# A change to a kernel

A Trainium2 kernel in raw Bass. Each change is traced through the code before it is run; then its result is given, and at the end why.

## The inputs

From the reference program:

~~~python
D_MODEL = 1024
BATCH = 1
SEQ = 512
DEPTH = 2
RET_HEADS = 4
RET_QK_DIM = 128
RET_V_DIM = 256
RET_QK_W = RET_HEADS * RET_QK_DIM
RET_V_W = RET_HEADS * RET_V_DIM
RET_CHUNK = 128
ROPE_BASE = 10000.0
POOL_WINDOWS = (2, 4, 8, 16)
POOL_GROUPS = 4
POOL_GROUP_DIM = D_MODEL // 8
POOL_W = POOL_GROUPS * POOL_GROUP_DIM
N_BRANCH = 2
IN_W = 2 * RET_QK_W + 2 * RET_V_W + POOL_W + N_BRANCH * D_MODEL
IN_SPLITS = (RET_QK_W, 2 * RET_QK_W, 2 * RET_QK_W + RET_V_W, 2 * RET_QK_W + 2 * RET_V_W,
             2 * RET_QK_W + 2 * RET_V_W + POOL_W, 2 * RET_QK_W + 2 * RET_V_W + POOL_W + D_MODEL)
N_EXPERTS = 16
N_GROUPS = 4
EXPERTS_PER_GROUP = N_EXPERTS // N_GROUPS
TOP_K = 2
D_EXPERT = D_MODEL // 2
MOE_BLOCK = 256
EPS = 1e-6
kernel_name = "hybrid_retention_pool_grouped_moe_adaln"
_drawn_inputs = setup_inputs
def setup_inputs(seed: int = 0) -> dict:
    key = jax.random.key(seed)
    ks = jax.random.split(key, 20)
    f32 = jnp.float32
    nrm = lambda k, shape, sc: jax.random.normal(k, shape, f32) * sc
    return {
        "x": nrm(ks[0], (BATCH, SEQ, D_MODEL), 1.0),
        "c": nrm(ks[1], (BATCH, D_MODEL), 1.0),
        "w_ada": nrm(ks[2], (DEPTH, D_MODEL, 6 * D_MODEL), 0.5 * D_MODEL ** -0.5),
        "b_ada": nrm(ks[3], (DEPTH, 6 * D_MODEL), 0.02),
        "norm1_g": 1.0 + nrm(ks[4], (DEPTH, D_MODEL), 0.02),
        "norm2_g": 1.0 + nrm(ks[5], (DEPTH, D_MODEL), 0.02),
        "w_in": nrm(ks[6], (DEPTH, D_MODEL, IN_W), D_MODEL ** -0.5),
        "w_ret_o": nrm(ks[7], (DEPTH, RET_V_W, D_MODEL), RET_V_W ** -0.5),
        "pool_w": nrm(ks[8], (DEPTH, POOL_GROUPS, POOL_GROUP_DIM, POOL_GROUP_DIM), POOL_GROUP_DIM ** -0.5),
        "pool_scale": 1.0 + nrm(ks[9], (DEPTH, POOL_W), 0.1),
        "w_pool_o": nrm(ks[10], (DEPTH, POOL_W, D_MODEL), POOL_W ** -0.5),
        "w_out": nrm(ks[11], (DEPTH, D_MODEL, D_MODEL), D_MODEL ** -0.5),
        "w_router": nrm(ks[12], (D_MODEL, N_EXPERTS), D_MODEL ** -0.5),
        "b_router": nrm(ks[13], (N_EXPERTS,), 0.01),
        "w_e_gate": nrm(ks[14], (DEPTH, N_EXPERTS, D_MODEL, D_EXPERT), D_MODEL ** -0.5),
        "w_e_up": nrm(ks[15], (DEPTH, N_EXPERTS, D_MODEL, D_EXPERT), D_MODEL ** -0.5),
        "w_e_down": nrm(ks[16], (DEPTH, N_EXPERTS, D_EXPERT, D_MODEL), D_EXPERT ** -0.5),
        "final_g": 1.0 + nrm(ks[17], (D_MODEL,), 0.02),
    }
def setup_inputs(seed=0):
    import zlib
    import numpy as np
    out = dict(_drawn_inputs(seed))
    spreads = {}
    factors = {}
    for name, (base, spread) in spreads.items():
        noise = np.random.default_rng([zlib.crc32(name.encode()), seed]).standard_normal(out[name].shape)
        drawn = base * np.exp(spread * noise) if base else spread * noise
        out[name] = __import__('jax').numpy.asarray(drawn.astype(out[name].dtype))
    for name, factor in factors.items():
        out[name] = (out[name] * factor).astype(out[name].dtype)
    return out
~~~

## The kernel

This version passes the check below. Parts that the changes do not touch are left out, as marked.

~~~python
from contextlib import ExitStack
import numpy as np
import concourse.bass as bass
from concourse import mybir
F32 = mybir.dt.float32
F32R = mybir.dt.float32r
I32 = mybir.dt.int32
ALU = mybir.AluOpType
ACT = mybir.ActivationFunctionType
AX = mybir.AxisListType.X
P = 128
D = 1024
T = 512
DEPTH = 2
NT = T // P
HEADS = 4
DK = 128
DV = 256
WINDOWS = (2, 4, 8, 16)
NE = 16
NG = 4
EPS = 1e-6
CAP = 128
# ... lines 24 to 31 stand in the diff
LAST = {g: FIRST[g] + n - 1 for g, n in GROUPS}
NGROUP = len(GROUPS)
MIX = sum(n for _, n in GROUPS)
EXP = 12
PROD = MIX + EXP * NE
NADA = 12
ADA_PIECES = 4
RAW_SLOTS = 8
W_SLOTS = 4
PRE = 4 * ADA_PIECES
RAW_MIX = MIX + NADA * ADA_PIECES
RAW = RAW_MIX + EXP * NE
# ... lines 44 to 66 stand in the diff
               ("diag0", 64), ("off", 64), ("xi", 4), ("vscale", 4), ("slotid", 8), ("rev16", 16), ("rev4", 4),
               ("ecap", 16), ("blockid", NOV), ("eid", 16), ("eps", 1), ("wr", 8 * NE), ("br", NE)]
# ... lines 69 to 108 left out
def rotary_tables():
    freqs = np.float32(10000.0) ** (-np.arange(0, DK, 2, dtype=np.float32) / np.float32(DK))
    ang = (np.arange(T, dtype=np.float32)[:, None] * freqs[None, :]).astype(np.float32).astype(np.float64)
    cos, sin = np.cos(ang), np.sin(ang)
    both = np.stack([np.concatenate([cos, cos], 1), np.concatenate([-sin, sin], 1)])
    return np.ascontiguousarray(both.reshape(2, NT, P, DK).transpose(2, 0, 1, 3).astype(np.float32))
def build(nc, w, x_in, c_in, consts, rotary, ada_rows, pool_w, pool_scale, final_g, out):
    mod = nc.dram_tensor("mod_rows", (DEPTH * NADA, 512), F32, kind="Internal").ap()
    x_state = nc.dram_tensor("x_state", (P, NT * D), F32, kind="Internal").ap()
# ... lines 118 to 121 left out
    with ExitStack() as ctx:
        def sem(name):
            return ctx.enter_context(nc.semaphore(name))
# ... lines 125 to 131 left out
        raw = sb("raw", [P, RAW_SLOTS, 1024], F32, region(32))
        w_hi = sb("w_hi", [P, W_SLOTS, 1024], F32R, region(16))
        w_lo = sb("w_lo", [P, W_SLOTS, 1024], F32R, region(16))
        hT_hi = sb("hT_hi", [P, 8, T], F32R, region(16))
        hT_lo = sb("hT_lo", [P, 8, T], F32R, region(16))
        hT = sb("hT", [P, 8, T], F32, at - 32 * 1024)
        ahead = sb("ahead", [P, AHEAD, 1024], F32, at - 32 * 1024)
        A = region(32)
        q_rot = sb("q_rot", [P, NT, 512], F32, A)
        k_rot = sb("k_rot", [P, NT, 512], F32, A + 8192)
        qT = sb("qT", [P, HEADS, T], F32, A + 16384)
        kT = sb("kT", [P, HEADS, T], F32, A + 24576)
        yT_hi = sb("yT_hi", [P, 8, T], F32R, A)
        yT_lo = sb("yT_lo", [P, 8, T], F32R, A + 16384)
# ... lines 146 to 161 left out
        B = region(16)
        y = sb("y", [P, NT, D], F32, B)
        ypT_hi = sb("ypT_hi", [P, 4, T], F32R, B)
        ypT_lo = sb("ypT_lo", [P, 4, T], F32R, B + 8192)
# ... lines 166 to 168 left out
        C = region(16)
        x = sb("x", [P, NT, D], F32, C)
        rope = sb("rope", [P, 2, NT, DK], F32, C)
        u = sb("u", [P, NT, 512], F32, C)
        mixT = sb("mixT", [P, 4, T], F32, C + 8192)
        merged = sb("merged", [P, 2, NT, 512], F32, C)
# ... lines 175 to 185 left out
        ada_acc = sb("ada_acc", [P, 2, 512], F32, region(4))
        ada_add = sb("ada_add", [1, 2, 512], F32, region(4))
        ada_row = sb("ada_row", [1, 512], F32, region(2))
        tmp = sb("tmp", [P, 2, 512], F32, region(4))
# ... lines 190 to 192 left out
        pw = sb("pw", [P, 4, P], F32, region(2))
# ... lines 194 to 200 left out
        pscale = small("pscale", 4)
        cond = small("cond", 8)
# ... lines 203 to 246 left out
        ps = ctx.enter_context(nc.psum_tensor("ps", [P, 8, 512], F32))
        ident = k("ident")
        landed = [sem(f"raw_landed{s}") for s in range(RAW_SLOTS)]
        ahead_landed = [sem(f"ahead_landed{i}") for i in range(2)]
        raw_used = sem("raw_used")
# ... lines 252 to 254 left out
        acc_free = sem("acc_free")
        unit_ready = sem("unit_ready")
        unit_hi = sem("unit_hi")
        unit_free = sem("unit_free")
# ... lines 259 to 262 left out
        first_mac = sem("first_mac")
        first_sum = sem("first_sum")
        first_copied = sem("first_copied")
        c_landed = sem("c_landed")
        consts_landed = sem("consts_landed")
        cond_sig = sem("cond_sig")
# ... lines 269 to 274 stand in the diff
        kv_used = sem("kv_used")
        state_ready = sem("state_ready")
# ... lines 277 to 280 left out
        gated = sem("gated")
        merged_add = sem("merged_add")
        x_added = sem("x_added")
        x_final = sem("x_final")
        ada_mac = sem("ada_mac")
        ada_sum = sem("ada_sum")
        ada_row_ready = sem("ada_row_ready")
# ... lines 288 to 294 stand in the diff
        gate_landed = sem("gate_landed")
        row_stored = [sem(f"row_stored{i}") for i in range(2)]
# ... lines 297 to 325 left out
        def land_value(l, r):
            return l * LANDS + 16 * ((PRE + r) // RAW_SLOTS + 1)
# ... lines 328 to 331 left out
        def acc_value(l, g, t):
            return l * (4 * NGROUP) + (4 * g + t + 1 + 4)
        def unit_value(l, name, n):
            return l * NUNIT + (UNIT0[name] + n + 1)
        OV_STEPS = 22
        def apart(eng):
            eng.sem_inc(steps, 1)
# ... lines 339 to 382 left out
        def _(act):
# ... lines 384 to 416 left out
            def second_norm_copy(l, t):
                for j in range(2):
                    n = 2 * t + j
                    act.wait_ge(unit_ready, unit_value(l, "h2", n))
                    act.activation(hT[:, 4 * j:4 * j + 4, t * P:(t + 1) * P],
                                   ps[:, 4 + (UNIT0["h2"] + n) % 2].rearrange("p (a b) -> p a b", a=4),
                                   ACT.Copy).then_inc(unit_free, 1)
            def unit_hi_half(l, name, n, dst, scale=1.0):
                act.wait_ge(unit_ready, unit_value(l, name, n))
# ... lines 426 to 437 stand in the diff
            def retention_head(l, h):
                for n in range(3):
                    i = 3 * h + n
                    act.wait_ge(kv_used, l * 12 + (i + 1 + 2))
                    act.activation(state[:, n], kv_sum[:, n], ACT.Copy, scale=GAMMA_C[h]).then_inc(state_ready, 1)
# ... lines 443 to 453 left out
            def acc_wait(l, g, t):
                if t < 3:
                    act.wait_ge(acc_ready, l * (3 * NGROUP) + (3 * g + t + 1))
                else:
                    act.wait_ge(w_used, w_done(l, LAST[NAMES[g]]))
# ... lines 459 to 465 stand in the diff
                            h = 2 * half + j
                            last = act.activation(y[:, t, h * DV:(h + 1) * DV], ps[:, t, j * DV:(j + 1) * DV],
                                                  ACT.Copy, scale=k("vscale")[:, h:h + 1])
                        last.then_inc(acc_free, 1)
# ... lines 470 to 475 stand in the diff
                        acc_wait(l, g, t)
                        act.wait_ge(gated, l * 8 + (4 * int(name[1]) + t + 1))
                        act.activation(tmp[:, t % 2], ps[:, t], ACT.Sigmoid).then_inc(gate_sig, 1)
                    elif name in ("ap0", "ap1"):
                        acc_wait(l, g, t)
                        act.activation(merged[:, int(name[2]), t], ps[:, t], ACT.Sigmoid).then_inc(acc_free, 1)
                    elif name in ("ar0", "ar1"):
                        acc_wait(l, g, t)
                        if name == "ar1":
                            act.wait_ge(merged_add, l * 8 + (t + 1))
                        act.activation(sig_ret[:, t], ps[:, t], ACT.Sigmoid).then_inc(acc_free, 1)
            def misc(l, name):
                if name == "u":
                    retention_pair(l, 0)
# ... lines 490 to 503 stand in the diff
                odd = e % 2
                last = e == NE - 1
                def hi_e(n):
                    r = e * EXP + n
                    if RAW_SLOTS <= r < RAW_SLOTS + AHEAD:
                        act.wait_ge(ahead_landed[(r - RAW_SLOTS) // 4], l * 16 + 16)
                    else:
                        turn = (PRE + RAW_MIX + r) // RAW_SLOTS + (1 if r < RAW_SLOTS else 0)
                        act.wait_ge(landed[r % RAW_SLOTS], l * LANDS + 16 * turn)
# ... lines 513 to 556 left out
            for t in range(1, NT):
                norm_hi(0, "h1", t)
            for l in range(DEPTH):
                if l:
                    for t in range(NT):
                        act.wait_ge(x_final, l * NT + (t + 1))
                        row_deviations(t)
                        if t >= 1:
# ... lines 565 to 574 stand in the diff
                    act.wait_ge(x_added, l * 8 + (t + 1))
                    first_half_squares(t)
# ... lines 577 to 617 left out
        def _(v):
# ... lines 619 to 623 left out
            v.sem_inc(y_read, 2)
            v.sem_inc(gated, 2)
# ... lines 626 to 628 left out
            v.tensor_tensor(cond[:], cond[:], cond_raw[:], ALU.mult)
            v.drain()
            v.tensor_copy(cond_wide[:], cond[:].unsqueeze(2).broadcast_to([P, 8, P])).then_inc(cond_ready, 1)
            def lo(l, q, r):
# ... lines 633 to 652 stand in the diff
                one = v.tensor_tensor(ada_row[:], ps[0:1, 7], ada_add[:, 0], ALU.add)
                if scale:
                    v.drain()
# ... lines 656 to 662 stand in the diff
                cols = slice(512 * half, 512 * half + 512)
                v.scalar_tensor_tensor(scale_row[:, cols], ps[:, 2 + half], 1.0, scale_row[:, cols], ALU.add, ALU.mult)
            v.drain()
            v.wait_ge(x_landed, 16 * NT)
            v.sem_inc(x_final, NT)
# ... lines 668 to 671 left out
            def norm_tile(l, which, name, t):
# ... lines 673 to 679 left out
                if which == 1 and t == NT - 1:
                    for half in range(2):
                        cols = slice(512 * half, 512 * half + 512)
# ... lines 683 to 694 left out
            def unit_lo_half(l, name, n, dst_hi, dst_lo, t, j):
                bank = 4 + (UNIT0[name] + n) % 2
                v.wait_ge(unit_hi, l * NSPLIT + (SPLIT0[name] + n + 1))
                where = (slice(None), slice(4 * j, 4 * j + 4), slice(t * P, (t + 1) * P))
                v.tensor_tensor(dst_lo[where], ps[:, bank].rearrange("p (a b) -> p a b", a=4), dst_hi[where],
                                ALU.subtract).then_inc(unit_free, 1)
            def acc_wait(l, g, t):
                if t < 3:
                    v.wait_ge(acc_ready, l * (3 * NGROUP) + (3 * g + t + 1))
                else:
                    v.wait_ge(w_used, w_done(l, LAST[NAMES[g]]))
# ... lines 706 to 727 stand in the diff
                        v.tensor_tensor(tmp[:, t % 2], tmp[:, t % 2], ps[:, t], ALU.mult).then_inc(acc_free, 1)
                        v.drain()
                        for j in range(2):
                            h = 2 * pair + j
                            yh = y[:, t, h * DV:(h + 1) * DV]
                            one = v.scalar_tensor_tensor(yh, yh, y_rs[:, 4 * h + t:4 * h + t + 1],
                                                         tmp[:, t % 2, j * DV:(j + 1) * DV], ALU.mult, ALU.mult)
# ... lines 735 to 753 stand in the diff
                v.tensor_tensor(tmp[:, t % 2], ps[:, t], gate_row[:, cols], ALU.mult).then_inc(acc_free, 1)
                v.drain()
                v.tensor_tensor(x[:, t, cols], x[:, t, cols], tmp[:, t % 2], ALU.add).then_inc(x_added, 1)
            def retention_pair(l, h0):
                def mask(h):
                    v.wait_ge(score_ready, l * HEADS + (h + 1))
                    v.tensor_tensor(scores[:, h % 2].rearrange("p (n c) -> p n c", n=NT),
                                    ps[:, 4 + h % 2].rearrange("p (n c) -> p n c", n=NT),
                                    k("causal").unsqueeze(1).broadcast_to([P, NT, P]), ALU.mult).then_inc(score_masked, 1)
                def kv(h):
                    for n in range(3):
# ... lines 765 to 770 left out
                        else:
                            src = ps[:, 6, DV:2 * DV] if n == 1 else ps[:, 0, 0:DV]
# ... lines 773 to 787 left out
                y_tiles(h0 + 1, 1, 1)
            def head_scales(l, pair):
# ... lines 790 to 804 stand in the diff
                        v.tensor_copy(mixT[:, g], ps[:, 4 + (UNIT0["mix"] + g) % 2]).then_inc(unit_free, 1)
# ... lines 806 to 836 stand in the diff
                pr4 = probs[:].rearrange("p (s e) -> p s e", e=4)
                rt3 = rt[:].rearrange("p (t e) -> p t e", e=NE)
# ... lines 839 to 1023 left out
            for l in range(DEPTH):
                if l == 0:
                    norm_tile(0, 0, "h1", 0)
# ... lines 1027 to 1031 left out
                        norm_tile(0, 0, "h1", t)
# ... lines 1033 to 1035 left out
                else:
                    for t in range(NT + 2):
                        if t < NT:
                            combine(l - 1, t)
                        if 1 <= t <= NT:
                            norm_tile(l, 0, "h1", t - 1)
# ... lines 1042 to 1055 stand in the diff
                    norm_tile(l, 1, "h2", t)
                route_tokens(l)
# ... lines 1058 to 1105 left out
        def _(pe):
            pe.sem_inc(w_used, W_SLOTS)
            pe.sem_inc(xgT_ready, 2)
            def three_passes(dst, a_hi, a_lo, b_hi, b_lo, start, stop):
                pe.matmul(dst, a_lo, b_hi, start=start, stop=False)
                pe.matmul(dst, a_hi, b_lo, start=False, stop=False)
                return pe.matmul(dst, a_hi, b_hi, start=False, stop=stop)
            def product(l, g, j, t):
                name, n = GROUPS[g]
                left_hi, left_lo = {"P": (ypT_hi, ypT_lo), "R": (yT_hi, yT_lo)}.get(name[0], (hT_hi, hT_lo))
                q = FIRST[name] + j
                s = q % W_SLOTS
                if t == 0:
                    pe.wait_ge(raw_used, raw_value(l, RAW_OF_W[q]))
                if j == 0:
# ... lines 1121 to 1130 stand in the diff
                    mm.then_inc(w_used, 1)
            def group(l, g):
                name, n = GROUPS[g]
# ... lines 1134 to 1155 stand in the diff
                        norm_transposes(l, 0, "h1", t + 1)
                    if g == NGROUP - 1 and t >= 2 and j == 2:
                        norm_transposes(l, 1, "h2", t - 2)
                    product(l, g, j, t)
            def unit(l, name, n):
                pe.wait_ge(unit_free, l * NUNIT + (UNIT0[name] + n + 1))
                return ps[:, 4 + (UNIT0[name] + n) % 2]
            def units_done(l, name):
                n = UNITS[name]
                pe.wait_ge(unit_free, l * NUNIT + (UNIT0[name] + n + 2))
            def transposes(l, name, n, src):
                bank = unit(l, name, n)
                for i in range(4):
                    one = pe.transpose(bank[:, i * P:(i + 1) * P], src[:, i * P:(i + 1) * P], ident)
                one.then_inc(unit_ready, 1)
# ... lines 1171 to 1187 left out
            def retention_pair(l, h0):
                def score(h):
                    for n in range(NT):
                        cols = slice(n * P, (n + 1) * P)
# ... lines 1192 to 1201 left out
                def y_tiles(h, part, bank):
                    if part == 0:
                        pe.wait_ge(score_masked, l * HEADS + (h + 1))
                    for n in (2 * part, 2 * part + 1):
                        dst = ps[:, bank, DV * (n % 2):DV * (n % 2) + DV]
# ... lines 1207 to 1224 left out
            def ada_reduce(a_all, slot):
                pe.wait_ge(ada_mac, a_all + 1)
                if not isinstance(a_all, int) or a_all:
# ... lines 1228 to 1240 stand in the diff
                        bank = unit(l, "mix", g)
                        for t in range(NT):
                            src = u[:, t, g * P:(g + 1) * P]
                            if t == 0:
                                pe.matmul(bank[:, 0:16], src, k("diag0")[:, 16 * g:16 * g + 16], start=True, stop=True)
                                one = pe.matmul(bank[:, 16:P], src, k("diag")[:, g * P + 16:(g + 1) * P], start=True, stop=True)
                            else:
                                pe.matmul(bank[:, t * P:(t + 1) * P], src, k("diag")[:, g * P:(g + 1) * P],
                                          start=True, stop=False)
                                one = pe.matmul(bank[:, t * P:t * P + 16], u[:, t - 1, g * P:(g + 1) * P],
                                                k("off")[:, 16 * g:16 * g + 16], start=False, stop=True)
# ... lines 1252 to 1267 stand in the diff
                    for i in range(4):
                        c = (4 * j + i) * P
                        one = pe.transpose(ps[:, 4 + j, i * P:(i + 1) * P], xg[e % XG_SLOTS][:, c:c + P], ident)
                    one.then_inc(xgT_ready, 1)
            def expert(l, e):
                E = l * NE + e
                q0 = l * PROD + e * EXP
                r0 = l * RAW + e * EXP
                odd = e % 2
                last = e == NE - 1
                def halves_ready(n):
                    pe.wait_ge(raw_used, r0 + (PRE + RAW_MIX + n + 1 + RAW_SLOTS))
                def gate_up(n):
# ... lines 1281 to 1284 left out
                    for i in range(2):
                        a = slice((2 * j + i) * P, (2 * j + i + 1) * P)
                        b = slice(512 * i, 512 * i + 512)
                        mm = three_passes(ps[:, half], xgT_hi[:, odd, a], xgT_lo[:, odd, a], w_hi[:, n % W_SLOTS, b],
                                          w_lo[:, n % W_SLOTS, b], j == 0 and i == 0, j == 3 and i == 1)
                    mm.then_inc(w_used, 1)
                def down(n):
# ... lines 1292 to 1297 left out
                    for i in range(2):
# ... lines 1299 to 1302 left out
                        mm = three_passes(ps[:, 2 + i], hidT_hi[:, a], hidT_lo[:, a], w_hi[:, n % W_SLOTS, b],
# ... lines 1304 to 1322 left out
            def first_column(a):
                for j in range(ADA_PIECES):
                    pe.wait_ge(landed[j], 16 * (a // 2 + 1))
                    for i in range(2):
                        mm = pe.matmul(ps[:, a], cond_wide[:, 2 * j + i], raw[:, j, 512 * i:512 * i + 512],
# ... lines 1328 to 1347 left out
            for l in range(DEPTH):
                pe.wait_ge(y_copied, l * NE + 1)
                norm_transposes(l, 0, "h1", 0)
                for t in range(NT):
                    pe.wait_ge(unit_free, unit_value(l, "h1", 2 * t + 1) + 2)
                    group_tile(l, 0, t)
# ... lines 1354 to 1361 stand in the diff
                router(l, 0)
                norm_transposes(l, 1, "h2", 2)
                router(l, 1)
                router(l, 2)
                norm_transposes(l, 1, "h2", 3)
# ... lines 1367 to 1420 left out
        def _(pool):
# ... lines 1422 to 1428 left out
            def broadcast_rows(dst, first, semaphore):
                src = mod[bass.ds(first, 2)].rearrange("a n -> (a n)").unsqueeze(0).broadcast_to([P, D])
# ... lines 1431 to 1443 left out
            for l in range(DEPTH):
# ... lines 1445 to 1453 left out
                for a in range(NADA):
# ... lines 1455 to 1460 left out
                    if a == 1:
                        for p in range(2):
                            pool.wait_ge(mod_stored[p], l * 96 + 16)
                        apart(pool)
                        broadcast_rows(gate_row, l * NADA, gate_landed)
                    if a == 5:
                        for p in range(2):
                            pool.wait_ge(mod_stored[p], l * 96 + 48)
# ... lines 1469 to 1477 stand in the diff
                    pool.dma_start(h_tiles[t], h_nat[:, t % 2].unsqueeze(1).broadcast_to([P, 2, D])).then_inc(row_stored[t % 2], 16)
                pool.wait_ge(x_added, l * 8 + 8)
                for p in range(2):
                    pool.wait_ge(mod_stored[p], l * 96 + 96)
                apart(pool)
                broadcast_rows(gate_row, l * NADA + 6, gate_landed)
# ... lines 1484 to 1599 left out
~~~

## The check

Each version is built for the chip and then run in the instruction-level simulator with its race detector on. The run must end, and the outputs must be finite and agree with the reference within bounds. A version can fail by a data race, a semaphore race, a deadlock, NaN or inf, wrong values, a read of memory that it has not written, or a refusal by the build. The simulator fills memory that was never written with NaN and refuses most reads of bytes that still belong to an earlier tile.

## Change 1, to the kernel above

~~~diff
--- before.py
+++ after.py
@@ -24,8 +24,8 @@
 LEVELS = T // CAP
 XG_SLOTS = 4
 NOV = 2 * T // CAP - 1
-GROUPS = [("q", 4), ("k", 4), ("v0", 4), ("v1", 4), ("u", 4), ("g0", 4), ("g1", 4), ("ap0", 4), ("P0", 2),
-          ("ap1", 4), ("P1", 2), ("ar0", 4), ("R0", 4), ("ar1", 4), ("R1", 4), ("O0", 4), ("O1", 4)]
+GROUPS = [("q", 4), ("k", 4), ("v0", 4), ("v1", 4), ("u", 4), ("g0", 4), ("g1", 4), ("ap0", 4), ("ar0", 4),
+          ("P0", 2), ("R0", 4), ("ap1", 4), ("P1", 2), ("ar1", 4), ("R1", 4), ("O0", 4), ("O1", 4)]
 NAMES = [g for g, _ in GROUPS]
 W_IN_COLUMN = {"q": 0, "k": 1, "v0": 2, "v1": 3, "g0": 4, "g1": 5, "u": 6, "ar0": 7, "ar1": 8, "ap0": 9, "ap1": 10}
 FIRST = {g: sum(n for _, n in GROUPS[:i]) for i, (g, _) in enumerate(GROUPS)}
@@ -44,23 +44,35 @@
 PIECES = PRE + DEPTH * RAW
 AHEAD = 8
 LANDS = 16 * (RAW - AHEAD) // RAW_SLOTS
+def piece_at(q):
+    g = next(i for i, name in enumerate(NAMES) if q <= LAST[name])
+    return g, q - FIRST[NAMES[g]]
+def ada_pieces_at(q):
+    g, j = piece_at(q)
+    if not 1 <= g <= NADA:
+        return []
+    n = ADA_PIECES // GROUPS[g][1]
+    return [(g - 1, n * j + i) for i in range(n)]
 def layer_stream():
     out = [("w", q) for q in range(W_SLOTS)]
     for q in range(MIX):
-        ends = [i for i, g in enumerate(NAMES) if LAST[g] == q]
-        if ends and ends[0] < NADA:
-            out += [("ada", ends[0], j) for j in range(ADA_PIECES)]
+        out += [("ada", a, j) for a, j in ada_pieces_at(q)]
         if q + W_SLOTS < MIX:
             out.append(("w", q + W_SLOTS))
     return out
 STREAM = layer_stream()
 RAW_OF_W = {s[1]: r for r, s in enumerate(STREAM) if s[0] == "w"}
 RAW_OF_ADA = {s[1:]: r for r, s in enumerate(STREAM) if s[0] == "ada"}
-UNIT_LIST = [("h1", 8), ("q", 4), ("k", 4), ("mix", 4), ("y", 8), ("pw", 4), ("m0", 4), ("m1", 4), ("h2", 8)]
+UNIT_LIST = [("h1", 8), ("q", 4), ("k", 4), ("mix", 4), ("y", 8), ("pw", 4), ("h2", 8)]
 UNITS = dict(UNIT_LIST)
 UNIT0 = {name: sum(n for _, n in UNIT_LIST[:i]) for i, (name, _) in enumerate(UNIT_LIST)}
 NUNIT = sum(UNITS.values())
 SPLIT_LIST = [u for u in UNIT_LIST if u[0] not in ("q", "k", "mix", "h2")]
+Y_UNITS = {"ap0": {2: (0, 1), 3: (2, 3)}, "ar0": {0: (4, 5), 1: (6, 7)}}
+PW_UNITS = {2: (0, 1), 3: (2, 3)}
+Y_AT = {("ap0", 2, 0): 0, ("ap0", 2, 2): 1, ("ap0", 3, 0): 2, ("ap0", 3, 2): 3,
+        ("ar0", 0, 1): 4, ("ar0", 0, 3): 5, ("ar0", 1, 1): 6, ("ar0", 1, 2): 7}
+PW_AT = {("ar0", 2, 0): 0, ("ar0", 2, 2): 1, ("ar0", 3, 0): 2, ("ar0", 3, 1): 3}
 SPLIT0 = {name: sum(n for _, n in SPLIT_LIST[:i]) for i, (name, _) in enumerate(SPLIT_LIST)}
 NSPLIT = sum(n for _, n in SPLIT_LIST)
 CONST_WIDTH = [("ident", P), ("causal", P), ("before", P), ("ones", P), ("iota", P), ("diag", 4 * P),
@@ -269,6 +281,8 @@
         x_std_ready = sem("x_std_ready")
         h_ready = sem("h_ready")
         rot_done = sem("rot_done")
+        merged_hi = sem("merged_hi")
+        merged_ready = sem("merged_ready")
         score_ready = sem("score_ready")
         score_masked = sem("score_masked")
         kv_ready = sem("kv_ready")
@@ -288,7 +302,7 @@
         ada_add_landed = sem("ada_add_landed")
         mod_stored = [sem(f"mod_stored{i}") for i in range(2)]
         x_saved = sem("x_saved")
-        x_back = sem("x_back")
+        x_back = [sem(f"x_back{i}") for i in range(2)]
         rope_landed = sem("rope_landed")
         pw_landed = sem("pw_landed")
         norm_rows = sem("norm_rows")
@@ -426,12 +440,6 @@
                 bank = 4 + (UNIT0[name] + n) % 2
                 act.activation(dst, ps[:, bank].rearrange("p (a b) -> p a b", a=4) if len(dst.shape) == 3 else ps[:, bank],
                                ACT.Copy, scale=scale).then_inc(unit_hi, 1)
-            def transposed_hi(l, name, dst, tiles, quads):
-                n = 0
-                for t in tiles:
-                    for j in quads:
-                        unit_hi_half(l, name, n, dst[:, 4 * j:4 * j + 4, t * P:(t + 1) * P])
-                        n += 1
             def norm_hi(l, name, t):
                 for j in range(2):
                     unit_hi_half(l, name, 2 * t + j, hT_hi[:, 4 * j:4 * j + 4, t * P:(t + 1) * P])
@@ -459,7 +467,9 @@
             def read_group(l, g):
                 name = NAMES[g]
                 for t in range(NT):
-                    if name in ("v0", "v1"):
+                    if name == "k":
+                        copy_rows(l, "k", t)
+                    elif name in ("v0", "v1"):
                         half = int(name[1])
                         acc_wait(l, g, t)
                         for j in range(2):
@@ -470,6 +480,7 @@
                     elif name == "u":
                         if t == 0:
                             act.wait_ge(x_saved, l * 16 + 16)
+                            act.wait_ge(rot_done, l * 8 + 8)
                         acc_wait(l, g, t)
                         act.activation(u[:, t], ps[:, t], ACT.Copy).then_inc(acc_free, 1)
                     elif name in ("g0", "g1"):
@@ -490,14 +501,36 @@
                     retention_pair(l, 2)
                     head_deviations(l, 0)
                     head_deviations(l, 1)
-                elif name == "ap0":
-                    transposed_hi(l, "y", yT_hi, range(NT), range(2))
-                    for g in range(4):
+                elif name == "R1":
+                    for b in range(4, 8):
+                        merged_high(l, b)
+            def copy_rows(l, name, t):
+                g = NAMES.index(name)
+                acc_wait(l, g, t)
+                dst = (q_rot if name == "q" else k_rot)[:, t]
+                act.activation(dst, ps[:, t], ACT.Copy).then_inc(acc_free, 1)
+            def merged_high(l, b):
+                act.wait_ge(merged_add, l * 8 + (b + 1))
+                act.activation(hT_hi[:, b], merged[:, b // 4, b % 4], ACT.Copy).then_inc(merged_hi, 1)
+            def during(l, name, j):
+                if name == "q":
+                    copy_rows(l, "q", j)
+                elif name in ("v0", "v1"):
+                    which, dst = ("q", qT) if name == "v0" else ("k", kT)
+                    act.wait_ge(unit_ready, unit_value(l, which, j))
+                    act.activation(dst[:, :, j * P:(j + 1) * P],
+                                   ps[:, 4 + (UNIT0[which] + j) % 2].rearrange("p (a b) -> p a b", a=HEADS),
+                                   ACT.Copy).then_inc(unit_free, 1)
+                elif name in Y_UNITS and j in Y_UNITS[name]:
+                    for n in Y_UNITS[name][j]:
+                        half, t = divmod(n, NT)
+                        unit_hi_half(l, "y", n, yT_hi[:, 4 * half:4 * half + 4, t * P:(t + 1) * P])
+                elif name == "ar0":
+                    for g in PW_UNITS[j]:
                         unit_hi_half(l, "pw", g, ypT_hi[:, g], scale=pscale[:, g:g + 1])
-                elif name == "ar1":
-                    transposed_hi(l, "m0", hT_hi, range(NT), [0])
-                elif name == "R1":
-                    transposed_hi(l, "m1", hT_hi, range(NT), [1])
+                elif name == "R1" and j < 2:
+                    for b in (2 * j, 2 * j + 1):
+                        merged_high(l, b)
             def expert(l, e):
                 E = l * NE + e
                 q0 = l * PROD + e * EXP
@@ -565,10 +598,11 @@
                             norm_hi(l, "h1", t - 1)
                     norm_hi(l, "h1", NT - 1)
                 for q in range(MIX):
-                    for g in range(NGROUP):
-                        if LAST[NAMES[g]] == q:
-                            read_group(l, g)
-                            misc(l, NAMES[g])
+                    g, j = piece_at(q)
+                    during(l, NAMES[g], j)
+                    if LAST[NAMES[g]] == q:
+                        read_group(l, g)
+                        misc(l, NAMES[g])
                     if q + W_SLOTS < MIX:
                         hi(l, q + W_SLOTS, RAW_OF_W[q + W_SLOTS])
                 for t in range(NT):
@@ -633,20 +667,18 @@
                 v.wait_ge(w_hi_ready, l * PROD + (q + 1))
                 v.tensor_tensor(w_lo[:, q % W_SLOTS], raw[:, r % RAW_SLOTS], w_hi[:, q % W_SLOTS],
                                 ALU.subtract).then_inc(raw_used, 1)
-            def ada_products(wait_piece, slot0, acc, done):
-                for j in range(ADA_PIECES):
-                    wait_piece(j)
-                    for i in range(2):
-                        piece = raw[:, (slot0 + j) % RAW_SLOTS, 512 * i:512 * i + 512]
-                        c = cond[:, 2 * j + i:2 * j + i + 1]
-                        if j == 0 and i == 0:
-                            one = v.tensor_scalar(ada_acc[:, acc], piece, c, None, ALU.mult)
-                        else:
-                            one = v.scalar_tensor_tensor(ada_acc[:, acc], piece, c, ada_acc[:, acc], ALU.mult, ALU.add)
-                        if i == 1:
-                            one.then_inc(raw_used, 1)
-                        last = v.drain()
-                last.then_inc(done, 1)
+            def ada_products(j, slot, acc):
+                for i in range(2):
+                    piece = raw[:, slot, 512 * i:512 * i + 512]
+                    c = cond[:, 2 * j + i:2 * j + i + 1]
+                    if j == 0 and i == 0:
+                        one = v.tensor_scalar(ada_acc[:, acc], piece, c, None, ALU.mult)
+                    else:
+                        one = v.scalar_tensor_tensor(ada_acc[:, acc], piece, c, ada_acc[:, acc], ALU.mult, ALU.add)
+                    if i == 1:
+                        one.then_inc(raw_used, 1)
+                    last = v.drain()
+                return last
             def ada_finish(a_all, scale):
                 v.wait_ge(ada_sum, a_all + 1)
                 v.wait_ge(ada_add_landed, (a_all + 1) * 16)
@@ -656,7 +688,10 @@
                     one = v.scalar_tensor_tensor(ada_row[:], ada_row[:], 1.0, ada_add[:, 1], ALU.add, ALU.mult)
                 one.then_inc(ada_row_ready, 1)
             for a in (1, 3):
-                ada_products(lambda j: v.wait_ge(landed[4 + j], 16 * (a // 2 + 1)), 4, a // 2, first_mac)
+                for j in range(ADA_PIECES):
+                    v.wait_ge(landed[4 + j], 16 * (a // 2 + 1))
+                    last = ada_products(j, 4 + j, a // 2)
+                last.then_inc(first_mac, 1)
             v.wait_ge(first_copied, 1)
             for half in range(2):
                 v.wait_ge(first_sum, 4 + half)
@@ -706,22 +741,7 @@
             def read_group(l, g):
                 name = NAMES[g]
                 for t in range(NT):
-                    if name in ("q", "k"):
-                        dst = (q_rot if name == "q" else k_rot)[:, t]
-                        if name == "q" and t == 0:
-                            v.wait_ge(rope_landed, l * 16 + 16)
-                        acc_wait(l, g, t)
-                        a4 = ps[:, t].rearrange("p (h d) -> p h d", h=HEADS)
-                        b4 = tmp[:, t % 2].rearrange("p (h d) -> p h d", h=HEADS)
-                        cos = rope[:, 0, t].unsqueeze(1)
-                        sin = rope[:, 1, t].unsqueeze(1)
-                        v.tensor_tensor(dst.rearrange("p (h d) -> p h d", h=HEADS), a4, cos.broadcast_to([P, HEADS, DK]), ALU.mult)
-                        v.tensor_tensor(b4[:, :, 0:64], a4[:, :, 64:128], sin[:, :, 0:64].broadcast_to([P, HEADS, 64]), ALU.mult)
-                        v.tensor_tensor(b4[:, :, 64:128], a4[:, :, 0:64], sin[:, :, 64:128].broadcast_to([P, HEADS, 64]),
-                                        ALU.mult).then_inc(acc_free, 1)
-                        v.drain()
-                        v.tensor_tensor(dst, dst, tmp[:, t % 2], ALU.add).then_inc(rot_done, 1)
-                    elif name in ("g0", "g1"):
+                    if name in ("g0", "g1"):
                         pair = int(name[1])
                         acc_wait(l, g, t)
                         v.wait_ge(gate_sig, l * 8 + (4 * pair + t + 1))
@@ -735,19 +755,20 @@
                         one.then_inc(gated, 1)
                     elif name in ("P0", "P1"):
                         acc_wait(l, g, t)
-                        v.wait_ge(acc_free, acc_value(l, g - 1, t))
+                        v.wait_ge(acc_free, acc_value(l, NAMES.index("ap" + name[1]), t))
                         m = merged[:, int(name[1]), t]
                         v.tensor_tensor(m, m, ps[:, t], ALU.mult).then_inc(acc_free, 1)
                     elif name in ("R0", "R1"):
                         acc_wait(l, g, t)
-                        v.wait_ge(acc_free, acc_value(l, g - 1, t))
+                        v.wait_ge(acc_free, acc_value(l, NAMES.index("ar" + name[1]), t))
                         m = merged[:, int(name[1]), t]
                         v.tensor_tensor(sig_ret[:, t], sig_ret[:, t], ps[:, t], ALU.mult).then_inc(acc_free, 1)
                         v.drain()
                         v.tensor_tensor(m, m, sig_ret[:, t], ALU.add).then_inc(merged_add, 1)
             def read_output(l, half, t):
+                if half == 0 and t % 2 == 0:
+                    v.wait_ge(x_back[t // 2], l * 16 + 16)
                 if half == 0 and t == 0:
-                    v.wait_ge(x_back, l * 16 + 16)
                     v.wait_ge(gate_landed, l * 32 + 16)
                 acc_wait(l, NGROUP - 2 + half, t)
                 cols = slice(512 * half, 512 * half + 512)
@@ -790,15 +811,48 @@
                 v.wait_ge(y_std_ready, l * 2 + (pair + 1))
                 v.reciprocal(y_rs[:, 8 * pair:8 * pair + 8], y_std[:, 8 * pair:8 * pair + 8])
                 v.drain()
+            def rotary(l, name, t):
+                if name == "q" and t == 0:
+                    v.wait_ge(rope_landed, l * 16 + 16)
+                v.wait_ge(acc_free, acc_value(l, NAMES.index(name), t))
+                dst = (q_rot if name == "q" else k_rot)[:, t]
+                a4 = dst.rearrange("p (h d) -> p h d", h=HEADS)
+                b4 = tmp[:, t % 2].rearrange("p (h d) -> p h d", h=HEADS)
+                cos = rope[:, 0, t].unsqueeze(1)
+                sin = rope[:, 1, t].unsqueeze(1)
+                v.tensor_tensor(b4[:, :, 0:64], a4[:, :, 64:128], sin[:, :, 0:64].broadcast_to([P, HEADS, 64]), ALU.mult)
+                v.tensor_tensor(b4[:, :, 64:128], a4[:, :, 0:64], sin[:, :, 64:128].broadcast_to([P, HEADS, 64]), ALU.mult)
+                v.drain()
+                v.tensor_tensor(a4, a4, cos.broadcast_to([P, HEADS, DK]), ALU.mult)
+                v.drain()
+                v.tensor_tensor(dst, dst, tmp[:, t % 2], ALU.add).then_inc(rot_done, 1)
+            def merged_low(l, b):
+                v.wait_ge(merged_hi, l * 8 + (b + 1))
+                v.tensor_tensor(hT_lo[:, b], merged[:, b // 4, b % 4], hT_hi[:, b], ALU.subtract).then_inc(merged_ready, 1)
+            def during(l, name, j):
+                g = NAMES.index(name)
+                if j == 1 and 2 <= g <= NADA + 1:
+                    a = g - 2
+                    n = l * NADA + a
+                    if n:
+                        v.wait_ge(mod_stored[(n - 1) % 2], 16 * ((n - 1) // 2 + 1))
+                    ada_finish(n, a in (4, 5, 10, 11))
+                if name in ("k", "v0"):
+                    rotary(l, "q" if name == "k" else "k", j)
+                elif name in Y_UNITS and j in Y_UNITS[name]:
+                    for n in Y_UNITS[name][j]:
+                        half, t = divmod(n, NT)
+                        unit_lo_half(l, "y", n, yT_hi, yT_lo, t, half)
+                elif name == "ar0":
+                    for n in PW_UNITS[j]:
+                        v.wait_ge(unit_hi, l * NSPLIT + (SPLIT0["pw"] + n + 1))
+                        v.scalar_tensor_tensor(ypT_lo[:, n], ps[:, 4 + (UNIT0["pw"] + n) % 2], pscale[:, n:n + 1],
+                                               ypT_hi[:, n], ALU.mult, ALU.subtract).then_inc(unit_free, 1)
+                elif name == "R1" and j < 2:
+                    for b in (2 * j, 2 * j + 1):
+                        merged_low(l, b)
             def misc(l, name):
-                if name == "v0":
-                    for which, dst in (("q", qT), ("k", kT)):
-                        for t in range(NT):
-                            v.wait_ge(unit_ready, unit_value(l, which, t))
-                            v.tensor_copy(dst[:, :, t * P:(t + 1) * P],
-                                          ps[:, 4 + (UNIT0[which] + t) % 2].rearrange("p (a b) -> p a b", a=HEADS)
-                                          ).then_inc(unit_free, 1)
-                elif name == "u":
+                if name == "u":
                     retention_pair(l, 0)
                     for g in range(4):
                         v.wait_ge(unit_ready, unit_value(l, "mix", g))
@@ -806,31 +860,16 @@
                     retention_pair(l, 2)
                     head_scales(l, 0)
                     head_scales(l, 1)
-                elif name == "ap0":
-                    for t in range(NT):
-                        for j in range(2):
-                            unit_lo_half(l, "y", 2 * t + j, yT_hi, yT_lo, t, j)
-                    for g in range(4):
-                        v.wait_ge(unit_hi, l * NSPLIT + (SPLIT0["pw"] + g + 1))
-                        v.scalar_tensor_tensor(ypT_lo[:, g], ps[:, 4 + (UNIT0["pw"] + g) % 2], pscale[:, g:g + 1],
-                                               ypT_hi[:, g], ALU.mult, ALU.subtract).then_inc(unit_free, 1)
-                elif name == "ar1":
-                    for t in range(NT):
-                        unit_lo_half(l, "m0", t, hT_hi, hT_lo, t, 0)
                 elif name == "R1":
-                    for t in range(NT):
-                        unit_lo_half(l, "m1", t, hT_hi, hT_lo, t, 1)
-            def ada_step(l, g):
-                if 1 <= g <= NADA:
-                    a = g - 1
-                    n = l * NADA + a
-                    if n:
-                        v.wait_ge(mod_stored[(n - 1) % 2], 16 * ((n - 1) // 2 + 1))
-                    ada_finish(n, a in (4, 5, 10, 11))
-                if g < NADA:
-                    r0 = RAW_OF_ADA[(g, 0)]
-                    ada_products(lambda j: v.wait_ge(landed[(r0 + j) % RAW_SLOTS], land_value(l, r0 + j)), r0, g % 2,
-                                 ada_mac)
+                    for b in range(4, 8):
+                        merged_low(l, b)
+            def ada_pieces(l, q):
+                for a, j in ada_pieces_at(q):
+                    r = RAW_OF_ADA[(a, j)]
+                    v.wait_ge(landed[r % RAW_SLOTS], land_value(l, r))
+                    last = ada_products(j, r % RAW_SLOTS, a % 2)
+                    if j == ADA_PIECES - 1:
+                        last.then_inc(ada_mac, 1)
             def route_tokens(l):
                 lg3 = lg[:].rearrange("p (t e) -> p t e", e=NE)
                 pr3 = probs[:].rearrange("p (t e) -> p t e", e=NE)
@@ -1042,14 +1081,15 @@
                         if t >= 2:
                             norm_lo(l, "h1", t - 2)
                 for q in range(LAST["O0"] + 1):
-                    for g in range(NGROUP - 1):
-                        if LAST[NAMES[g]] == q:
-                            read_group(l, g)
-                            if NAMES[g] == "O0":
-                                for t in range(NT):
-                                    read_output(l, 0, t)
-                            misc(l, NAMES[g])
-                            ada_step(l, g)
+                    g, j = piece_at(q)
+                    during(l, NAMES[g], j)
+                    ada_pieces(l, q)
+                    if LAST[NAMES[g]] == q:
+                        read_group(l, g)
+                        if NAMES[g] == "O0":
+                            for t in range(NT):
+                                read_output(l, 0, t)
+                        misc(l, NAMES[g])
                     lo(l, q + W_SLOTS, RAW_OF_W[q + W_SLOTS])
                 for t in range(NT):
                     read_output(l, 1, t)
@@ -1121,10 +1161,15 @@
                     pe.wait_ge(acc_free, l * (4 * NGROUP) + (4 * g + t + 1))
                 for i in range(2):
                     cols = slice(t * P, (t + 1) * P)
-                    w_cols = slice(512 * i, 512 * i + 512)
-                    mm = three_passes(ps[:, t], left_hi[:, 2 * j + i, cols], left_lo[:, 2 * j + i, cols],
-                                      w_hi[:, s, w_cols], w_lo[:, s, w_cols],
-                                      j == 0 and i == 0, j == n - 1 and i == 1)
+                    first, last = j == 0 and i == 0, j == n - 1 and i == 1
+                    if name[0] in "aPR":
+                        w_cols = slice(512 * i + t * P, 512 * i + (t + 1) * P)
+                        mm = three_passes(ps[:, t], w_hi[:, s, w_cols], w_lo[:, s, w_cols],
+                                          left_hi[:, 2 * j + i], left_lo[:, 2 * j + i], first, last)
+                    else:
+                        w_cols = slice(512 * i, 512 * i + 512)
+                        mm = three_passes(ps[:, t], left_hi[:, 2 * j + i, cols], left_lo[:, 2 * j + i, cols],
+                                          w_hi[:, s, w_cols], w_lo[:, s, w_cols], first, last)
                 if j == n - 1 and t < NT - 1:
                     mm.then_inc(acc_ready, 1)
                 if t == NT - 1:
@@ -1134,22 +1179,28 @@
                 if name == "g0":
                     pe.wait_ge(kv_used, l * 12 + (12 + 2))
                     pe.wait_ge(y_read, l * 16 + (16 + 2))
+                if name == "P0":
+                    units_done(l, "pw")
                 for j in range(n):
                     for t in range(NT):
-                        if name == "R1" and j == 1 and t % 2 == 0:
-                            merged_transposes(l, 0, t)
-                        if name == "O0":
-                            if (j, t) == (0, 0):
-                                units_done(l, "m0")
-                            elif j == 1 and t % 2 == 0:
-                                merged_transposes(l, 1, t)
-                            elif (j, t) == (2, 0):
-                                units_done(l, "m1")
+                        if name == "O0" and t == 0:
+                            pe.wait_ge(merged_ready, l * 8 + (2 * j + 2))
+                        if (j, t) == (0, 3) and 2 <= g <= NADA + 1:
+                            ada_reduce(l * NADA + (g - 2), (g - 2) % 2)
+                        if name in ("v0", "v1") and t == 2:
+                            which, src = ("q", q_rot) if name == "v0" else ("k", k_rot)
+                            pe.wait_ge(rot_done, l * 8 + (4 * (which == "k") + j + 1))
+                            transposes(l, which, j, src[:, j])
+                        if (name, j, t) in Y_AT:
+                            m = Y_AT[(name, j, t)]
+                            half, tile = divmod(m, NT)
+                            pe.wait_ge(gated, l * 8 + (m + 1 + 2))
+                            transposes(l, "y", m, y[:, tile, 512 * half:512 * half + 512])
+                        if (name, j, t) in PW_AT:
+                            m = PW_AT[(name, j, t)]
+                            pe.wait_ge(pw_landed, l * 32 + 32)
+                            pe.matmul(unit(l, "pw", m), pw[:, m], mixT[:, m], start=True, stop=True).then_inc(unit_ready, 1)
                         product(l, g, j, t)
-            def merged_transposes(l, half, t0):
-                for t in (t0, t0 + 1):
-                    pe.wait_ge(merged_add, l * 8 + (4 * half + t + 1))
-                    transposes(l, ("m0", "m1")[half], t, merged[:, half, t])
             def group_tile(l, g, t):
                 for j in range(GROUPS[g][1]):
                     if g == 0 and t < NT - 1 and j == 2:
@@ -1228,13 +1279,8 @@
                     pe.wait_ge(ada_row_ready, a_all)
                 pe.matmul(ps[0:1, 7], k("ones")[:, 0:1], ada_acc[:, slot], start=True, stop=True).then_inc(ada_sum, 1)
             def misc(l, name):
-                if name == "v0":
-                    pe.wait_ge(rot_done, l * 8 + 8)
-                    for which, src in (("q", q_rot), ("k", k_rot)):
-                        for t in range(NT):
-                            transposes(l, which, t, src[:, t])
+                if name == "u":
                     units_done(l, "k")
-                elif name == "u":
                     retention_pair(l, 0)
                     pe.wait_ge(score_masked, l * HEADS + 2)
                     for g in range(4):
@@ -1252,16 +1298,6 @@
                         one.then_inc(unit_ready, 1)
                     units_done(l, "mix")
                     retention_pair(l, 2)
-                elif name == "ap0":
-                    pe.wait_ge(gated, l * 8 + (8 + 2))
-                    for t in range(NT):
-                        for j in range(2):
-                            transposes(l, "y", 2 * t + j, y[:, t, 512 * j:512 * j + 512])
-                    pe.wait_ge(pw_landed, l * 32 + 32)
-                    for g in range(4):
-                        bank = unit(l, "pw", g)
-                        pe.matmul(bank, pw[:, g], mixT[:, g], start=True, stop=True).then_inc(unit_ready, 1)
-                    units_done(l, "pw")
             def gathered_transposes(l, e):
                 pe.wait_ge(gathered[e % XG_SLOTS], 16 * ((l * NE + e) // XG_SLOTS + 1))
                 for j in range(2):
@@ -1354,8 +1390,6 @@
                 for g in range(1, NGROUP - 1):
                     group(l, g)
                     misc(l, NAMES[g])
-                    if 1 <= g <= NADA:
-                        ada_reduce(l * NADA + (g - 1), (g - 1) % 2)
                 for t in range(NT):
                     group_tile(l, NGROUP - 1, t)
                 pe.wait_ge(ada_row_ready, l * NADA + NADA)
@@ -1469,9 +1503,11 @@
                         apart(pool)
                         broadcast_rows(shift_row, l * NADA + 2, norm_rows)
                         broadcast_rows(scale_row, l * NADA + 4, norm_rows)
-                pool.wait_ge(unit_ready, l * NUNIT + (UNIT0["m1"] + 4))
-                apart(pool)
-                pool.dma_start(x[:].rearrange("p t d -> p (t d)"), x_state).then_inc(x_back, 16)
+                for half in range(2):
+                    pool.wait_ge(merged_ready, l * 8 + (4 * half + 4))
+                    apart(pool)
+                    pool.dma_start(x[:, 2 * half:2 * half + 2].rearrange("p t d -> p (t d)"),
+                                   x_state[:, half * 2 * D:(half + 1) * 2 * D]).then_inc(x_back[half], 16)
                 for t in range(NT):
                     pool.wait_ge(h_ready, l * 8 + (4 + t + 1))
                     apart(pool)
~~~

### Trace

1. Diff in order.
 - GROUPS is reordered; indices become q0 k1 v0=2 v1=3 u4 g0=5 g1=6 ap0=7 ar0=8 P0=9 R0=10 ap1=11 P1=12 ar1=13 R1=14 O0=15 O1=16.
 - ada pieces are spread over weight steps q; STREAM follows.
 - Units m0 and m1 go. UNIT0: h1 0, q 8, k 12, mix 16, y 20, pw 28, h2 32, NUNIT 40. SPLIT0: h1 0, y 8, pw 16.
 - New semaphores merged_hi and merged_ready; x_back becomes a pair.
 - ACT copies q and k to q_rot and k_rot, evicts qT and kT, and splits y, pw and merged.
 - DVE gets in-place rotary, merged_low, piecewise ada.
 - PE computes a/P/R groups feature-major and places transposes inside groups.
 - The pool reloads x in halves.

2. Stream. Group 1 has n = 4//4 = 1, so q=4 gives ada (0,0), then w8. P0 (q=36,37) gives two ada pieces each, and P1 (q=46,47) likewise. Total 48 + 64 = 112 = RAW_MIX. DVE runs `ada_pieces(l, q)`, then `lo(l, q + W_SLOTS, ...)`: the STREAM order, so the in-order raw_used count still names the right slot.

3. ada chain. Does ada_acc[a%2] get overwritten early? Products of a run in group a+1; the reduce is in group a+2 at (0,3), after `ada_mac >= a+1`; `ada_finish` runs there at j==1 and waits ada_sum. Products of a+2 start in group a+3. P0 and P1 have n=2, so j==1 exists. a=11 lands at g=13, the top of `2 <= g <= NADA + 1`. The reduce's ada_row_ready wait guards bank 7. Each partial product is followed by a drain.

4. Group q. ACT at q=0 copies tile 0, then issues hi(4), which needs w_used from product (j=0,t=3). PE reaches tile 3 without needing banks back, because each tile has its own bank and the norm halves were issued earlier. No cycle. At layer 1 ACT writes q_rot only after `norm_hi(l, "h1", NT - 1)`, hence after DVE's combine of every tile.

5. Rotary. DVE waits `acc_free, acc_value(l, NAMES.index(name), t)`, incremented by the ACT copy. Both tmp products read the raw halves, a drain follows, `a4` is scaled by cos in place, another drain, then the add. The formula matches the removed one. rope is now read until v0, and u shares C with it: is u written too soon? The added `act.wait_ge(rot_done, l * 8 + 8)` stands before the first u copy. It also orders ACT's g0 writes of tmp.

6. q and k transposes. PE in v0 step j waits rot_done 8l+j+1, produced by DVE in group k step j; in v1 it waits 8l+4+j+1, produced in v0. v0 j=0 needs acc_free of k, from ACT at q=7, and w8, from hi/lo at q=4. ACT at q=8 then waits for a transpose that PE can reach. kv's read of k_rot is covered by v1 j=3 waiting for 8. y holding v1 is covered by group u's j==0 acc_free waits.

7. unit_free has two incrementers. Can ACT's free of unit 8 stand for DVE's free of unit 7? Group 0 tile 3 waits `unit_value(l, "h1", 7) + 2`, so all h1 units are free first. Later changes of owner within a layer pass `units_done` for k and pw.

8. acc_free also mixes ACT and DVE. In groups 1 to 15, which `group` runs with t innermost and n>=2, group g's first reader needs acc_ready at j=n-1, and PE has by then waited for all four tiles of group g-1; q at layer 1 starts only after DVE's h1 norm of that layer, which follows DVE's O1 reads. An early substitute increment is impossible; O0 and O1 are both DVE's.

9. y units, half-major. Unit 0 is at ap0 (2,0), 1 at (2,2), 2 at (3,0): unit index 22 waits unit_free 40l+23, which needs unit 20 freed, done by DVE at q=30. Unit 4 at ar0 (0,1) needs unit 22, freed at q=31. Unit 6 at (1,1) needs unit 24, freed at q=32. pw 0 at (2,0) needs unit 26, freed at q=33; pw 3 at (3,1) needs unit 29, freed at q=34. ACT and DVE visit those q in the same order. `gated >= 8l+m+1+2` matches pair-major increments.

10. Region B: ypT overlays y. ACT's pw half waits unit_ready of a pw matmul issued after the last y transpose, and the Trainium skill states matmuls complete in program order. P0 begins with `units_done(l, "pw")`, covering yT and ypT, halves included.

11. Region C: mixT is merged[:,1]. Its last read is pw in ar0; ap1 writes it after acc_ready of group 11. u is dead after mix, before ap0. sig_ret is written earlier in the order, in ar0, used in R0, and ar1's write waits merged_add. Its address lies in left-out lines, so any alias is undecided.

12. Feature-major products. The stationary operand `w_hi[:, s, 512*i + t*P ...]` is [128,128]; moving `left_hi[:, 2*j + i]` is [128,512]. The output is features by tokens in one 2 KiB bank. Each accumulation group owns bank t; transposes start in 4 and 5 and the reduce in 7, so no first flag clears a live group. Gate and projection use the same layout, and merged[:, half, t] is feature block 4*half+t, exactly what O0 needs in hT[:, b].

13. hT overwrite. `merged_high` for b=0 runs at q=52, after ACT read ar1 tile 3 under `w_used, w_done(...)`, so ar1, the last mixer reader before O0, is finished. hT_lo follows merged_hi. Blocks 4–7 wait for DVE's R1 reads, which need w52–55, already split. O0 step j waits merged_ready 8l+2j+2, the two blocks it reads.

14. x reload. x tiles 0–1 are 8 KiB, exactly merged[:,0]; the pool waits merged_ready 8l+4, by which both halves' readers are through, then 8l+8 for the rest. Slice offsets half*2*D match x_state. DVE waits x_back[0] at t=0 and x_back[1] at t=2 with 16l+16, one DMA per layer each. x_saved precedes through ACT's u wait.

15. Removed waits. The old gated 8+2 is replaced by per-unit waits ending at m=7. The old `units_done` for m0 and m1 is replaced by merged_ready; h2 units start after pw is fully freed. New ACT operands are SBUF or PSUM sources with SBUF destinations, legal; DVE's low half has both inputs in SBUF starting at partition 0.

16. Weighing. No printed line gives a failure. The riskiest new accesses are the in-group overwrite of hT, closed by ACT's w_used wait on ar1, and u over rope, closed by the rot_done wait. The remaining doubt is sig_ret's unseen address and other left-out lines. The forecast is a pass.

Verdict before the run: it passes the check (chance of passing: 83 in 100).

### Result

The version passed the check. It also gave the right result on a Trainium2 chip.

## Why change 1 passed

A near version failed with a semaphore race:

~~~text
SemaphoreRace: DVE (I-4976) waits for semaphore $154 x_back >= 16, which can be met by Pool (I-15623) (incremented it to 16) and also by Pool (I-15626) (incremented it to 32): on hardware the wait may pass after either.
~~~

From that version to this one:

~~~diff
--- before.py
+++ after.py
@@ -281,5 +281,4 @@
         x_std_ready = sem("x_std_ready")
         h_ready = sem("h_ready")
-        qk_copied = sem("qk_copied")
         rot_done = sem("rot_done")
         merged_hi = sem("merged_hi")
@@ -304,5 +303,5 @@
         mod_stored = [sem(f"mod_stored{i}") for i in range(2)]
         x_saved = sem("x_saved")
-        x_back = sem("x_back")
+        x_back = [sem(f"x_back{i}") for i in range(2)]
         rope_landed = sem("rope_landed")
         pw_landed = sem("pw_landed")
@@ -510,8 +509,5 @@
                 acc_wait(l, g, t)
                 dst = (q_rot if name == "q" else k_rot)[:, t]
-                act.activation(dst, ps[:, t], ACT.Copy)
-                act.drain()
-                act.sem_inc(acc_free, 1)
-                act.sem_inc(qk_copied, 1)
+                act.activation(dst, ps[:, t], ACT.Copy).then_inc(acc_free, 1)
             def merged_high(l, b):
                 act.wait_ge(merged_add, l * 8 + (b + 1))
@@ -772,5 +768,5 @@
             def read_output(l, half, t):
                 if half == 0 and t % 2 == 0:
-                    v.wait_ge(x_back, l * 32 + 16 * (t // 2 + 1))
+                    v.wait_ge(x_back[t // 2], l * 16 + 16)
                 if half == 0 and t == 0:
                     v.wait_ge(gate_landed, l * 32 + 16)
@@ -819,5 +815,5 @@
                 if name == "q" and t == 0:
                     v.wait_ge(rope_landed, l * 16 + 16)
-                v.wait_ge(qk_copied, l * 8 + (4 * (name == "k") + t + 1))
+                v.wait_ge(acc_free, acc_value(l, NAMES.index(name), t))
                 dst = (q_rot if name == "q" else k_rot)[:, t]
                 a4 = dst.rearrange("p (h d) -> p h d", h=HEADS)
@@ -1512,5 +1508,5 @@
                     apart(pool)
                     pool.dma_start(x[:, 2 * half:2 * half + 2].rearrange("p t d -> p (t d)"),
-                                   x_state[:, half * 2 * D:(half + 1) * 2 * D]).then_inc(x_back, 16)
+                                   x_state[:, half * 2 * D:(half + 1) * 2 * D]).then_inc(x_back[half], 16)
                 for t in range(NT):
                     pool.wait_ge(h_ready, l * 8 + (4 + t + 1))
~~~

The place most easily broken is the reload of `x` in two halves. Pool issues the second load after `merged_ready, l * 8 + (4 * half + 4)`, that is 8l+8. DVE makes those increments in `merged_low`, before its first `read_output`. So nothing holds the second load until DVE's wait for the first has passed, and both loads can be in flight.

In the near version both loads raised one `x_back`, and DVE waited `l * 32 + 16 * (t // 2 + 1)`, which is 16 at layer 0 and t = 0. The message says that this wait can be met by I-15623 or by I-15626. The Trainium skill's DMA page gives the rule: 16 engines finish independently, so two DMAs in flight on one semaphore can reach a count before the first has landed. DVE could then add into stale tiles 0 and 1; that outcome was not run.

Here `.then_inc(x_back[half], 16)` and `v.wait_ge(x_back[t // 2], l * 16 + 16)` leave one load per layer on each semaphore. The `qk_copied` lines also differ, but the message does not name them. The bytes are free by then: `merged_ready` at 8l+4 follows both readers of `merged[:, 0]`.

The trace in hindsight. The forecast was right. Step 14 decided it: x_back[0] and x_back[1], "one DMA per layer each". It did not spell out that both loads can be in flight together, which the near version's message shows. The recount holds: 64 + 48 = 112 pieces; unit bases 8, 12, 16, 20, 28, 32 and 40 in all; y unit index 22 needs unit 20; hT blocks start at q=52. Step 11 left sig_ret's address open and step 16 other left-out lines; the pass shows no conflict from them in this run. The risks that step 16 named, hT over ar1's reads and u over rope, are real and closed by the lines it cited.

To carry over. When one DMA is split into several that may be in flight together, check that every increment a wait does not count is on another semaphore, or is ordered after that wait or after the increments that the wait counts.
